# A change to a kernel

A Trainium2 kernel in Tile. Each change is traced through the code before it is run; then its result is given, and at the end why.

## The inputs

From the reference program:

~~~python
D_MODEL = 4096
BATCH = 1
SEQ = 256
DEPTH = 2
N_MEM = 256
REC_WIDTH = 3 * D_MODEL // 4
XA_HEADS = 4
XA_HEAD_DIM = D_MODEL // (4 * XA_HEADS)
XA_WIDTH = XA_HEADS * XA_HEAD_DIM
IN_WIDTH = 2 * REC_WIDTH + 2 * XA_WIDTH
MIX_WIDTH = REC_WIDTH + XA_WIDTH
S5_GROUP = 16
S5_GROUPS = REC_WIDTH // S5_GROUP
S5_STATE = 64
S5_DT_MIN = 1e-3
S5_DT_MAX = 1e-1
LRU_BLOCK = 256
LRU_BLOCKS = REC_WIDTH // LRU_BLOCK
LRU_C = 8.0
CONV_W = 4
N_MIXERS = 2
N_A = (DEPTH + 1) // 2
N_B = DEPTH // 2
EPS = 1e-6
kernel_name = 'hybrid_s5_rglru_memxattn_sandwich'
~~~

The reference program's inputs, by name, type and shape:

~~~text
x: float32 [1, 256, 4096]
mem: float32 [1, 256, 4096]
w_in: float32 [2, 4096, 8192]
w_kv: float32 [2, 4096, 2048]
w_out: float32 [2, 4096, 4096]
pre_norm: float32 [2, 4096]
post_norm: float32 [2, 4096]
mem_norm: float32 [2, 4096]
s5_lam_re: float32 [1, 192, 64]
s5_lam_im: float32 [1, 192, 64]
s5_log_step: float32 [1, 192]
s5_b_re: float32 [1, 192, 64, 16]
s5_b_im: float32 [1, 192, 64, 16]
s5_c_re: float32 [1, 192, 16, 64]
s5_c_im: float32 [1, 192, 16, 64]
s5_d: float32 [1, 3072]
s5_w_glu: float32 [1, 3072, 3072]
s5_b_glu: float32 [1, 3072]
lru_conv_w: float32 [1, 4, 3072]
lru_conv_b: float32 [1, 3072]
lru_w_a: float32 [1, 12, 256, 256]
lru_b_a: float32 [1, 12, 256]
lru_w_x: float32 [1, 12, 256, 256]
lru_b_x: float32 [1, 12, 256]
lru_lam: float32 [1, 3072]
~~~

## The kernel

This version passes the check below. Parts that the changes do not touch are left out, as marked.

~~~python
from collections import deque
from contextlib import ExitStack
import numpy as np
import concourse.bass as bass
import concourse.tile as tile
from concourse import mybir
from concourse._compat import with_exitstack
from concourse.masks import make_identity
F32 = mybir.dt.float32
F32R = mybir.dt.float32r
I32 = mybir.dt.int32
AF = mybir.ActivationFunctionType
ALU = mybir.AluOpType
PSUM = bass.MemoryType.PSUM
DRAM = bass.MemoryType.DRAM
D = 4096
T = 256
E = 3072
XA = 1024
EPS = 1e-6
KD = D // 128
KE = E // 128
KX = XA // 128
NT = 96
BT = 48
TH = T // 2
MAGIC = 12582912.0
SM = {}
_o = 0
for _n, _w in (("pre", 2 * KD), ("post", 2 * KD), ("memg", 2 * KD), ("d", KE), ("bglu", KE),
               ("cw", 4 * KE), ("cb", KE), ("ba", KE), ("bx", KE), ("lam", KE)):
    SM[_n] = (_o, _w)
    _o += _w
SM_W = _o
def size(ap):
    n = 1
    for s in ap.shape[1:]:
        n *= s
    return n
class Trunk:
    def __init__(self, ctx, tc, I, out):
        self.tc, self.nc, self.I, self.out = tc, tc.nc, I, out
# ... lines 43 to 47 left out
        self.step = -6
        self.side = deque()
        self.steps = []
# ... lines 51 to 54 left out
    def _dve(self, c, n=512):
        self.dve_t += c
        if n <= 128 and self.pen:
            if self.pieces:
                self.fill()
            else:
                self.dve_t += self.pen
    def tt(self, out, a, b, op):
        self._dve(1.04 * size(out) + 70, size(out))
        self.nc.vector.tensor_tensor(out=out, in0=a, in1=b, op=op)
    def add(self, out, a, b):
        self.tt(out, a, b, ALU.add)
    def sub(self, out, a, b):
        self.tt(out, a, b, ALU.subtract)
    def mul(self, out, a, b):
        self.tt(out, a, b, ALU.mult)
    def stt(self, out, a, s, b, op0, op1):
        self._dve(1.04 * size(out) + 130, size(out))
        self.nc.vector.scalar_tensor_tensor(out=out, in0=a, scalar=s, in1=b, op0=op0, op1=op1)
    def ts(self, out, a, s1, op0, s2=None, op1=None):
        self._dve(0.55 * size(out) + 70, size(out))
        if op1 is None:
            self.nc.vector.tensor_scalar(out=out, in0=a, scalar1=s1, scalar2=None, op0=op0)
        else:
            self.nc.vector.tensor_scalar(out=out, in0=a, scalar1=s1, scalar2=s2, op0=op0, op1=op1)
    def vcopy(self, out, a):
        self._dve(0.7 * size(out) + 70)
        self.nc.vector.tensor_copy(out=out, in_=a)
    def recip(self, out, a):
        self._dve(7 * size(out) + 70)
        self.nc.vector.reciprocal(out=out, in_=a)
    def act(self, out, a, f=AF.Identity, **kw):
        self.act_t += 0.86 * size(out) + 110
        self.nc.scalar.activation(out=out, in_=a, func=f, **kw)
    def acopy(self, out, a):
        self.act_t += 0.86 * size(out) + 110
        self.nc.scalar.copy(out=out, in_=a)
    def mm(self, out, lhsT, rhs, start, stop, cost):
        self.pe_t += cost
        self.nc.tensor.matmul(out, lhsT=lhsT, rhs=rhs, start=start, stop=stop)
    def dma(self, out, in_):
        out, in_ = (a.bitcast(F32) if a.dtype == F32R else a for a in (out, in_))
        self.nc.sync.dma_start(out=out, in_=in_)
    def fill(self):
        if self.pieces:
            self.pieces.popleft()()
    def at(self, k, fn):
        self.due.setdefault(max(k, self.step + self.late), deque()).append(fn)
    def hook(self, i, fn):
        self.hooks.setdefault(i, []).append(fn)
    def setup(self):
        tc, ctx = self.tc, self.ctx
        P = lambda name, bufs, **kw: ctx.enter_context(tc.tile_pool(name=name, bufs=bufs, **kw))
        self.cpool = P("const", 1)
        self.wraw = P("wraw", 3)
        self.whi = P("whi", 6)
        self.wlo = P("wlo", 6)
        self.big = P("big", 1)
        self.ev = P("ev", 3)
        self.stp = P("st", 2)
        self.ps_acc = P("psacc", 4, space=PSUM)
        self.ps_x = P("psx", 3, space=PSUM)
        self.ps_m = P("psm", 1, space=PSUM)
        self.pm = self.ps_m.tile([128, 2, T], F32, name="pm")
        self.dram = P("dram", 1, space=DRAM)
        dt = lambda n, s, d=F32: self.dram.tile(s, d, name=n, tag=n)
# ... lines 121 to 125 left out
        self.sil = dt("sil", [KE, 128, T])
# ... lines 127 to 129 left out
        self.qd = [dt(f"qd{i}", [KX, 128, T]) for i in range(2)]
        self.sq = [dt(f"sqd{i}", [KX, 128, T]) for i in range(2)]
        self.kd = [dt(f"kd{i}", [KX, 128, T]) for i in range(2)]
        self.vd = [dt(f"vd{i}", [2, 128, XA]) for i in range(2)]
        c = self.cpool
        self.sm = c.tile([128, SM_W], F32, name="sm")
        self.ones = c.tile([128, 128], F32, name="ones")
        self.ident = c.tile([128, 128], F32, name="ident")
        self.n4sp = c.tile([128, KE], F32, name="n4sp")
        self.acc = c.tile([128, 2, T], F32, name="acc")
        self.rbx = c.tile([128, T], F32, name="rbx")
        self.rbm = c.tile([128, T], F32, name="rbm")
        self.colm = c.tile([128, 2], F32, name="colm")
        self.nc.vector.memset(self.ones, 1.0)
        make_identity(self.nc, self.ident)
    def small(self, name, i, n=1):
        o = SM[name][0] + i
        return self.sm[:, o:o + n]
    def acc_square(self, src, first):
        sq = self.stp.tile([128, 2, T], F32, name="sq", tag="sq", bufs=1)
        self.act(sq, src, AF.Square)
        if first:
            self.vcopy(self.acc, sq)
        else:
            self.add(self.acc, self.acc, sq)
    def rstd(self, rb, col, when, then=None):
        nc = self.nc
        st = {}
        def s0():
            ps = self.pm[:, 0, :]
            st["ps"] = ps
            for n in range(2):
                for j in range(2):
                    self.mm(ps[:, n:n + 1], self.acc[:, j, n * 128:n * 128 + 128], self.ones[:, 0:1],
                            j == 0, j == 1, 100)
        def s1():
            v = self.stp.tile([128, 8], F32, name="nv", tag="nv", bufs=2)
            st["v"] = v
            self.ts(v[:, 0:2], st["ps"][:, 0:2], 1.0 / D, ALU.mult, EPS, ALU.add)
            self.act(v[:, 2:4], v[:, 0:2], AF.Sqrt)
            self.act_t += 2700
        def s2():
            v = st["v"]
            self.recip(v[:, 4:6], v[:, 2:4])
            self.mul(v[:, 6:8], v[:, 4:6], v[:, 4:6])
            self.mul(v[:, 6:8], v[:, 6:8], v[:, 0:2])
            self.ts(v[:, 6:8], v[:, 6:8], -0.5, ALU.mult, 1.5, ALU.add)
            self.mul(col, v[:, 4:6], v[:, 6:8])
            dg = self.ev.tile([128, T], F32, name="dg", tag="e1")
            st["dg"] = dg
            for n in range(2):
                self.ts(dg[:, n * 128:n * 128 + 128], self.ident, col[:, n:n + 1], ALU.mult)
        def s3():
            ps = self.pm[:, 0, :]
            st["ps2"] = ps
            for n in range(2):
                self.mm(ps[:, n * 128:n * 128 + 128], self.ones, st["dg"][:, n * 128:n * 128 + 128],
                        True, True, 220)
        def s4():
            if rb is not None:
                self.vcopy(rb, st["ps2"])
            if then is not None:
                then()
        for i, f in zip((1, 2, 3, 5, 6), (s0, s1, s2, s3, s4)):
            self.at(when + i, f)
    def prep(self, src, gain, layer, dst, ks, square=False, last=False, rb=None, col=None):
        st = self.stp.tile([128, 2, T], F32, name="st", tag="st")
        for j, k in enumerate(ks):
            self.dma(st[:, j, :], src[k])
        def go():
            for j, k in enumerate(ks):
                g = self.small(gain, layer * KD + k)
                self.act(dst[:, 0, k, :], st[:, j, :], AF.Identity, scale=g)
                self.stt(dst[:, 1, k, :], st[:, j, :], g, dst[:, 0, k, :].bitcast(F32), ALU.mult, ALU.subtract)
            if square:
                self.acc_square(st, ks[0] == 0)
                if last:
                    self.rstd(rb, col, self.step + 1)
        return go
    def prep_phase(self, start, src, gain, layer, dst, square=False, rb=None, col=None, spacing=1):
        def load(c):
            if c >= KD // 2:
                return
            f = self.prep(src, gain, layer, dst(), (2 * c, 2 * c + 1), square, c == KD // 2 - 1, rb, col)
            def go():
                f()
                load(c + 2)
            self.hook(start + int(c * spacing), go)
        self.hook(start - 3, lambda: load(0))
        self.hook(start - 2, lambda: load(1))
    def add_phase(self, w, nm, ks, operand, evac, mc=4, kc=2, vproj=False, ready=lambda kg: True, m0=0,
                  whole=False):
        nkg = len(ks) // kc
        for mg in range(nm // mc):
            grp = {}
            for kg in range(nkg):
                self.steps.append(dict(w=w, idx=mg * nkg + kg, mg=mg, kg=kg, nkg=nkg, grp=grp, mc=mc, kc=kc,
                                       ks=ks[kg * kc:kg * kc + kc], operand=operand, evac=evac, v=vproj, m0=m0, whole=whole,
                                       ready=(lambda mg=mg, kg=kg: mg > 0 or ready(kg))))
    def load_w(self, i):
        if not 0 <= i < len(self.steps):
            return
        s = self.steps[i]
        raw = self.wraw.tile([128, 1024], F32, name="raw", tag="raw")
        self.dma(raw, s["w"][s["idx"]])
        s["raw"] = raw
    def split_w(self, i):
# ... lines 237 to 239 left out
        raw = s.pop("raw")
        s["hi"], s["lo"] = [], []
        for h in range(2):
            hi = self.whi.tile([128, 512], F32R, name="hi", tag="hi")
            lo = self.wlo.tile([128, 512], F32R, name="lo", tag="lo")
# ... lines 245 to 248 left out
            for j in range(np_):
                def piece(j=j, h=h, hi=hi, lo=lo, n=512 // np_):
                    c = slice(j * n, j * n + n)
                    r = slice(h * 512 + j * n, h * 512 + j * n + n)
                    self.sub(lo[:, c], raw[:, r], hi[:, c].bitcast(F32))
                self.pieces.append(piece)
    def mm_step(self, i):
        s = self.steps[i]
        if "custom" in s:
            s["custom"](s)
            return
        hi, lo = s["hi"], s["lo"]
        X = s["operand"]()
        grp, mc, kc = s["grp"], s["mc"], s["kc"]
        if s["kg"] == 0:
            if s["v"]:
                grp["acc"] = [self.ps_acc.tile([128, 512], F32, name="acc", tag="acc") for _ in range(2)]
            else:
                grp["acc"] = [self.ps_acc.tile([128, 2, T], F32, name="acc", tag="acc") for _ in range(mc // 2)]
        end = s["kg"] == s["nkg"] - 1
        order = [(kk, range(mc)) for kk in range(kc)]
        if end and not s["v"]:
            order = [(kk, (m,)) for m in range(mc) for kk in range(kc)]
        for kk, ms in order:
            k = s["ks"][kk]
            first = s["kg"] == 0 and kk == 0
            last = end and kk == kc - 1
            xh, xl = X[:, 0, k, :], X[:, 1, k, :]
            if s["v"]:
                wh, wl = hi[kk], lo[kk]
                for n in range(2):
                    a = grp["acc"][n]
                    r = slice(n * 128, n * 128 + 128)
                    self.mm(a, xh[:, r], wh, first, False, 217)
                    self.mm(a, xl[:, r], wh, False, False, 217)
                    self.mm(a, xh[:, r], wl, False, last, 217)
            else:
                for m in ms:
                    a = grp["acc"][m // 2][:, m % 2, :]
                    h, c = (kk * mc + m) // 4, (kk * mc + m) % 4 * 128
                    wh, wl = hi[h][:, c:c + 128], lo[h][:, c:c + 128]
                    self.mm(a, wh, xh, first and m % 2 == 0, False, 109)
                    self.mm(a, wh, xl, False, False, 109)
                    self.mm(a, wl, xh, False, last and m % 2 == 1, 109)
        if s["kg"] == s["nkg"] - 1:
            acc = grp["acc"]
            if s["v"]:
                for n in range(2):
                    self.at(self.step + 1 + 2 * n, lambda n=n: s["evac"](s["m0"] + s["mg"], n, acc[n]))
            else:
                if s["whole"]:
                    self.at(self.step + 1, lambda: s["evac"](s["mg"] * mc, acc, 0))
                for m in range(0 if s["whole"] else mc):
                    self.at(self.step + 1 + (max(0, m - 1) if mc != 4 else m), lambda m=m: s["evac"](s["m0"] + s["mg"] * mc + m, acc[m // 2][:, m % 2, :]))
        del s["hi"], s["lo"]
    def run_side(self):
        while self.side and self.dve_t < self.pe_t and self.act_t < self.pe_t:
            self.late = 1
            try:
                if next(self.side[0]) == "wait":
                    return
            except StopIteration:
                self.side.popleft()
            finally:
                self.late = 0
# ... lines 314 to 341 left out
    def e(self, tag, dt=F32):
        return self.ev.tile([128, T], dt, name=tag, tag=tag)
    def ev_u0(self, m, ps):
        u = self.e("e1")
        v = lambda t: t.rearrange("p (t e) -> p e t", e=2)
        self.mul(u.rearrange("p (e t) -> p e t", e=2), v(ps), v(self.rbx))
        def c():
            self.dma(self.uF[m], u)
            self.done.add(("u", m))
        self.at(self.step + 2, c)
    def ev_silu(self, dst):
        def f(m, ps):
            g, sg, o = self.e("e1"), self.e("e2"), self.e("e3")
            self.mul(g, ps, self.rbx)
            self.act(sg, g, AF.Sigmoid)
            self.at(self.step + 1, lambda: self.mul(o, g, sg))
            self.at(self.step + 2, lambda: self.dma(dst[m], o))
        return f
    def ev_row(self, dst, rb):
        def f(m, ps):
            o = self.e("e1")
            self.mul(o, ps, rb)
            self.at(self.step + 2, lambda: self.dma(dst[m], o))
        return f
    def ev_v(self, dst, tag="sq"):
        def f(half, n, ps):
            o = self.stp.tile([128, 2, T], F32, name=tag, tag=tag, bufs=1 if tag == "sq" else 2).rearrange("p a b -> p (a b)")
            self.act(o, ps, AF.Identity, scale=self.colm[:, n:n + 1])
            self.dma(dst[n, :, half * 512:half * 512 + 512], o)
        return f
    def put_mixed(self, X, k, y):
        self.acopy(X[:, 0, k, :], y)
        self.at(self.step + 1, lambda: self.sub(X[:, 1, k, :], y, X[:, 0, k, :].bitcast(F32)))
    def ev_glu(self, m, ps):
        st = self.stp.tile([128, 2, T], F32, name="st", tag="st")
        self.dma(st[:, 0, :], self.gF[m])
        self.dma(st[:, 1, :], self.sil[m])
        sg, y = self.e("e1"), self.e("e2")
        self.act(sg, ps, AF.Sigmoid, bias=self.small("bglu", m))
        def b():
            self.mul(y, sg, st[:, 0, :])
            self.mul(y, y, st[:, 1, :])
            self.put_mixed(self.B, m, y)
        self.at(self.step + 1, b)
    def ev_out(self, layer, m, accs, i, out, last):
        ps = accs[i]
        sq = self.stp.tile([128, 2, T], F32, name="sq", tag="sq", bufs=1)
        self.act(sq, ps, AF.Square)
        for j in range(2):
            out(m + j, ps[:, j, :], self.small("post", layer * KD + m + j))
        def b():
            if m == 0:
                self.vcopy(self.acc, sq)
            else:
                self.add(self.acc, self.acc, sq)
            if i == 0:
                self.ev_out(layer, m + 2, accs, 1, out, last)
            elif m == KD - 2:
                last()
        self.at(self.step + 1, b)
    def ev_out0(self, m, accs, i):
        def out(k, ps, g):
            o = self.e(("e1", "e2")[k % 2])
            self.act(o, ps, AF.Identity, scale=g)
            self.at(self.step + 2, lambda: self.dma(self.og[k], o))
        def last():
            self.rstd(self.rbx, self.colm2, self.step, then=self.boundary)
            self.boundary_begin()
            self.boundary_load(0)
            self.boundary_load(1)
        self.ev_out(0, m, accs, i, out, last)
    def boundary_begin(self):
        self.bdctx = ExitStack()
        self.bd = self.bdctx.enter_context(self.tc.tile_pool(name="bd", bufs=3))
        self.bdl = {}
    def boundary_load(self, c):
        if c >= KD // 2:
            return
        o = self.bd.tile([128, 2, T], F32, name="bo", tag="bo", bufs=2)
        for j in range(2):
            self.dma(o[:, j, :], self.og[2 * c + j])
        self.bdl[c] = o
    def boundary(self):
        self.B = self.big.tile([128, 2, KD, T], F32R, name="Bhn", tag="B")
        rb = self.rbx.unsqueeze(1).to_broadcast([128, 2, T])
        for c in range(KD // 2):
            r = {}
            def f0(c=c, r=r):
                o = self.bdl.pop(c)
                h = self.bd.tile([128, 2, T], F32, name="bh", tag="bh", bufs=4)
                r["h"] = h
                self.mul(h, o, rb)
                self.nc.gpsimd.dma_start(out=h, in_=self.I["x"][2 * c:2 * c + 2].rearrange("k p t -> p k t"),
                                         accum_op=ALU.add)
                self.boundary_load(c + 2)
            def f1(c=c, r=r):
                for j in range(2):
                    k = 2 * c + j
                    self.act(self.B[:, 0, k, :], r["h"][:, j, :], AF.Identity, scale=self.small("pre", KD + k))
                r["sq"] = self.bd.tile([128, 2, T], F32, name="bs", tag="bs", bufs=1)
                self.act(r["sq"], r["h"], AF.Square)
# ... lines 443 to 460 left out
    def set_rb(self):
        self.rbx = self.rbx2
        self.bdctx.close()
        self.lru_begin()
    def ev_g1(self, m, ps):
        st = self.stp.tile([128, 2, T], F32, name="st", tag="st")
        self.dma(st[:, 0, :], self.hs[m])
        g, sg = self.e("e1"), self.e("e2")
        self.mul(g, ps, self.rbx)
        self.act(sg, g, AF.Sigmoid)
        def b():
            self.mul(g, g, sg)
            self.mul(g, g, st[:, 0, :])
            self.put_mixed(self.A, m, g)
        self.at(self.step + 1, b)
    def ev_out1(self, m, accs, i):
        if m == 0:
            self.fin = self.big.tile([128, 2, KD, T], F32, name="Bfin", tag="B")
        def out(k, ps, g):
            self.act(self.fin[:, 0, k, :], ps, AF.Identity, scale=g)
            self.dma(self.fin[:, 1, k, :], self.h1[k])
        self.ev_out(1, m, accs, i, out, lambda: self.rstd(None, self.colm2, self.step, then=self.final))
    def final(self):
        k0 = 0
# ... lines 485 to 496 left out
    def poly(self, p, x, cs):
        self.ts(p, x, cs[0], ALU.mult, cs[1], ALU.add)
        for i, c in enumerate(cs[2:]):
            self.mul(p, p, x)
            self.fill()
            self.ts(p, p, c, ALU.add)
            self.fill()
            if i % 2:
                yield
# ... lines 506 to 581 left out
    def s5(self):
        I, at = self.I, self.at
        es = ExitStack()
        sp = es.enter_context(self.tc.tile_pool(name="s5", bufs=2))
        X0 = self.big.tile([128, 16384], F32, name="Bs5", tag="B")
        XN = BT * 2 * (TH + 1)
        X = X0[:, 0:XN].rearrange("p (n c t) -> p n c t", n=BT, c=2)
        tail = lambda o, n: X0[:, XN + o:XN + o + n]
        cf = sp.tile([128, 6 * NT], F32, name="cf", bufs=1)
        ar, ai, kr, nki, k2r, nk2i = (cf[:, i * NT:(i + 1) * NT] for i in range(6))
        A2 = sp.tile([128, NT, 2, 2], F32, name="A2", bufs=1)
# ... lines 593 to 644 left out
        d0s = [sp.tile([128, 128], F32, name=f"d0{i}", tag=f"d0{i}", bufs=1) for i in range(2)]
        W = [sp.tile([128, 1024], F32, name=f"W{i}", tag=f"W{i}", bufs=1) for i in range(2)] + [tail(2560, 1024)]
        W = [w.rearrange("p (i j c q) -> p i j c q", i=2, j=2, c=2) for w in W]
# ... lines 648 to 651 left out
        ps = self.ps_x.tile([128, 2, T], F32, name="psa", tag="x")
# ... lines 653 to 660 left out
        for f in self.s5_a_b(X0[:, 4096:], 0, KE // 2):
            yield f() if f else "wait"
        for _ in range(3):
            yield "wait"
        self.ab = deque(self.s5_a_b(tail(0, 3072), 12, 6) + self.s5_a_b(tail(0, 3072), 18, 6))
        self.nc.gpsimd.memset(X[:, :, :, 0:1], 0.0)
        st = {}
        def x_load(ct, w, u):
            u = u.rearrange("p (i t) -> p i t", i=2)
            src = self.uF[ct].rearrange("(i j c) (e t) -> j e c i t", i=2, j=2, e=2)
            for e, b in enumerate((self.bD, I["s5b"])):
                bv = b.rearrange("(i j c) t k q -> j t c i k q", i=2, j=2)
                for j in range(2):
                    r = slice(64 * j + 32 * e, 64 * j + 32 * e + 32)
                    self.dma(w[r, :, j], bv[j, ct])
                    self.dma(u[r], src[j, e])
            st["x", ct] = (w, u, self.step)
        def x_mm(blk, ct):
            w, u, _ = st.pop(("x", ct))
            for i in range(2):
                ps = self.ps_x.tile([128, 2, 2, TH], F32, name="psx", tag="x")
                for j in range(2):
                    for c in range(2):
                        self.mm(ps[:, j, c, :], w[:, i, j, c, :], u[:, i, :], True, True, 218)
                n = 4 * ct - blk * BT + 2 * i
                self.acopy(X[:, n:n + 2, :, 1:], ps)
        v4 = lambda t: t.rearrange("p (c j m) -> p c j m", c=2, j=4)
        def y_load(ct, part):
            s = st.setdefault(ct, {})
            if part == 0:
                s["craw"] = v4(tail(1536 + 256 * (ct % 2), 256))
                self.dma(s["craw"], I["s5c"][ct])
            elif part == 1:
                s["b2"] = v4(tail(2048 + 256 * (ct % 2), 256))
                self.dma(s["b2"], I["s5b2"][ct])
            else:
                s["u"] = sp.tile([128, T], F32, name="u", tag="u")
                self.dma(s["u"], self.uF[ct])
        def y_coef(ct):
            s = st[ct]
            P = v4(tail(3584, 256))
            Q = v4(sp.tile([128, 256], F32, name="cQ", tag="cQ", bufs=1))
            g = self.nc.gpsimd
            for i, (re, im) in enumerate(((kr, nki), (k2r, nk2i))):
                C = v4(tail(2560 + 512 * (ct % 2) + 256 * i, 256))
# ... lines 706 to 711 left out
        def d0_mm(ct):
            s = st[ct]
            d = self.pm[:, 0, 0:32]
            for k in range(2):
                for j in range(4):
                    self.mm(d[32 * j:32 * j + 32], s["b2"][:, k, j, :], s["C", 0][:, k, j, :], k == 0, k == 1, 66)
        def d0_copy(ct):
            d = d0s[ct % 2]
            for j in range(4):
                r = slice(32 * j, 32 * j + 32)
                self.acopy(d[r, r], self.pm[r, 0, 0:32])
# ... lines 723 to 735 left out
        def y_tasks(blk, ct, S):
# ... lines 737 to 740 left out
            def f3():
                self.stt(y.rearrange("p (t e) -> p e t", e=2), s["u"].rearrange("p (e t) -> p e t", e=2),
                         self.small("d", ct), s["y"], ALU.mult, ALU.add)
            def f4():
                self.act(w, y, AF.Square)
                self.act(w, w, AF.Identity, scale=0.044715, bias=self.ones[:, 0:1])
            def f8():
                r["h"] = sp.tile([128, T], F32R, name="gh", tag="gh", bufs=1)
                self.acopy(r["h"], y)
            def f9():
                gl = sp.tile([128, T], F32R, name="gl", tag="gl", bufs=1)
                self.sub(gl, y, r["h"].bitcast(F32))
                self.dma(self.gF[ct], y)
                self.dma(self.gHL[0, ct], r["h"])
                self.dma(self.gHL[1, ct], gl)
                self.done.add(("g", ct))
                del st[ct]
# ... lines 758 to 771 left out
        for blk in range(NT // BT):
# ... lines 773 to 790 left out
            for t in range(1, TH):
                m = sp.tile([128, BT, 2, 2], F32, name="m", tag="m")
# ... lines 793 to 808 left out
            S = self.step + 6
# ... lines 810 to 814 left out
    def s5_a_b(self, region, t0, n):
        tt = slice(t0, t0 + n)
        A, B, P, Q = (region[:, 128 * n * i:128 * n * i + 128 * n].rearrange("p (t k q) -> p t k q", k=2, q=64)
# ... lines 818 to 823 left out
        def load():
            self.dma(B, self.I["s5bc"][:, tt])
            for j, g, r in rows:
                self.dma(A[r].rearrange("p t k q -> p t (k q)"),
                         a5[j, g, tt].unsqueeze(0).to_broadcast([16, n, 128]))
        def add(h):
            self.sub(P[:, h, 0], P[:, h, 0], Q[:, h, 1])
            self.fill()
            self.add(P[:, h, 1], P[:, h, 1], Q[:, h, 0])
        def store():
            for j, g, r in rows:
                self.dma(b5[j, g, g, :, tt], P[r])
# ... lines 836 to 838 left out
    def seqfill(self):
        if self.pieces:
            self.fill()
        else:
            self._dve(130)
    def attention(self, layer, X):
        es = ExitStack()
        ap = es.enter_context(self.tc.tile_pool(name=f"att{layer}", bufs=2))
        L = {}
        def load(h):
            if h >= 4:
                return
            q = ap.tile([128, 2, T], F32, name="q", tag="q")
            k = ap.tile([128, 2, T], F32, name="k", tag="k")
            v = ap.tile([128, 2, T], F32, name="v", tag="v")
            s = ap.tile([128, 2, T], F32, name="s", tag="s")
            for j in range(2):
                self.dma(q[:, j], self.qd[layer][2 * h + j])
                self.dma(k[:, j], self.kd[layer][2 * h + j])
                self.dma(s[:, j], self.sq[layer][2 * h + j])
                self.dma(v[:, j], self.vd[layer][j, :, h * 256:h * 256 + 256])
            L[h] = (q, k, v, s)
        load(0)
        for _ in range(3):
            yield "wait"
        for h in range(4):
            load(h + 1)
            q, k, v, s = L.pop(h)
            ps = self.ps_x.tile([128, 2, T], F32, name="pss", tag="x")
# ... lines 868 to 871 left out
            p = ap.tile([128, 2, T], F32, name="p", tag="p", bufs=1)
            sc = ap.tile([128, 8], F32, name="sc", tag="sc")
# ... lines 874 to 888 left out
            pT = ap.tile([128, 2, T], F32, name="pT", tag="pT", bufs=1)
            pst = self.ps_x.tile([128, 2, T], F32, name="pst", tag="x")
# ... lines 891 to 899 left out
            pso = self.ps_x.tile([128, 2, T], F32, name="pso", tag="x")
# ... lines 901 to 912 left out
    def lru_setup(self):
        lam = self.small("lam", 0, KE)
        lp = self.lp
        s = [lp.tile([128, KE], F32, name=f"ls{i}", tag=f"ls{i}", bufs=1) for i in range(6)]
        ki = lp.tile([128, KE], I32, name="lki", tag="lki", bufs=1)
# ... lines 918 to 935 left out
    def lru_begin(self):
        self.lpctx = ExitStack()
        self.lp = self.lpctx.enter_context(self.tc.tile_pool(name="lru", bufs=2))
        self.side.append(self.lru_setup())
    def lru_block(self, b, G):
        lp, at = self.lp, self.at
        L = self.lru[b] = {}
        cw = lambda t, m: self.small("cw", t * KE + m)
        def load():
            L["u"] = lp.tile([128, 2, T], F32, name="u", tag="u", bufs=1)
            for j in range(2):
                self.dma(L["u"][:, j], self.uF[2 * b + j])
        def c0():
            L["xc"] = lp.tile([128, 2, T], F32, name="xc", tag="xc")
            for j in range(2):
                m = 2 * b + j
                self.act(L["xc"][:, j], L["u"][:, j], AF.Identity, scale=cw(3, m), bias=self.small("cb", m))
        def c1(j):
            xc, u = L["xc"][:, j], L["u"][:, j]
            for s in (1, 2, 3):
                self.stt(xc[:, s:], u[:, :T - s], cw(3 - s, 2 * b + j), xc[:, s:], ALU.mult, ALU.add)
                self.fill()
        def c2():
            L["xhl"] = lp.tile([128, 2, 2, T], F32R, name="xhl", tag="xhl", bufs=1)
            self.acopy(L["xhl"][:, 0], L["xc"])
        def c3():
            self.sub(L["xhl"][:, 1], L["xc"], L["xhl"][:, 0].bitcast(F32))
        def g0(m):
            i = 2 * b + m
            if m == 0:
                L["r"] = lp.tile([128, 2, T], F32, name="r", tag="r", bufs=1)
                L["ig"] = lp.tile([128, 2, T], F32, name="ig", tag="ig", bufs=1)
            r, ig = L["r"][:, m], L["ig"][:, m]
            self.act(r, L["ps"][0][:, m], AF.Sigmoid, bias=self.small("ba", i))
            self.act(ig, L["ps"][1][:, m], AF.Sigmoid, bias=self.small("bx", i))
            self.act(r, r, AF.Tanh, scale=self.n4sp[:, i:i + 1])
        def g1():
            L["q"] = lp.tile([128, 2, T], F32, name="q", tag="q", bufs=1)
            self.ts(L["q"], L["r"], -1.0, ALU.mult, 1.0, ALU.add)
            self.mul(L["xc"], L["ig"], L["xc"])
        def g2():
            self.act(L["ig"], L["r"], AF.Sqrt, scale=-1.0)
            self.act_t += 2700
            self.recip(L["q"][:, 0], L["q"][:, 0])
        def g3():
            self.recip(L["q"][:, 1], L["q"][:, 1])
        def g4():
            L["a"] = lp.tile([128, 2, T], F32, name="a", tag="a", bufs=1)
            self.stt(L["a"], L["r"], 1.0, L["q"], ALU.add, ALU.mult)
            self.fill()
            self.stt(L["ig"], L["q"], 2.0, L["ig"], ALU.mult, ALU.mult)
        def g5():
            self.nc.vector.memset(L["ig"][:, :, 0:1], 1.0)
            self.fill()
            self.mul(L["xc"], L["xc"], L["ig"])
        def g6():
            for m in range(2):
                self._dve(480)
                self.nc.vector.tensor_tensor_scan(out=L["r"][:, m], data0=L["a"][:, m], data1=L["xc"][:, m],
                                                  initial=0.0, op0=ALU.mult, op1=ALU.add)
        def g7():
            for m in range(2):
                self.dma(self.hs[2 * b + m], L["r"][:, m])
            del self.lru[b]
# ... lines 1000 to 1004 left out
    def gate_step(self, s):
        L = self.lru[s["idx"]]
        hi, lo = s["hi"], s["lo"]
        ps = [self.ps_x.tile([128, 2, T], F32, name="psg", tag="x") for _ in range(2)]
# ... lines 1009 to 1022 left out
    def build(self):
        I, nc = self.I, self.nc
        self.setup()
        c = self.cpool
        self.colm2 = c.tile([128, 2], F32, name="colm2")
        self.rbx2 = c.tile([128, T], F32, name="rbx2")
        self.dma(self.sm, I["small"])
        self.act(self.colm2, self.ones[:, 0:2])
        self.A = self.big.tile([128, 2, KD, T], F32R, name="A", tag="A")
        allk = list(range(KD))
        A, B = (lambda: self.A), (lambda: self.B)
        self.lru = {}
        mark = {}
        self.add_phase(I["w_u0a"], 8, allk, A, self.ev_u0, mc=8, kc=1)
        self.add_phase(I["w_u0b"], 4, allk, A, self.ev_u0, mc=2, kc=4, m0=8)
        self.add_phase(I["w_u0c"], KE - 12, allk, A, self.ev_u0, m0=12)
        self.add_phase(I["w_g0"], KE, allk, A, self.ev_silu(self.sil))
        self.add_phase(I["w_gq0"], KX, allk, A, self.ev_silu(self.sq[0]))
        self.add_phase(I["w_q0"], KX, allk, A, lambda m, ps: self.ev_row(self.qd[0], self.rbx)(m, ps))
        mark["k0"] = len(self.steps)
        self.add_phase(I["w_k0"], KX, allk, A, self.ev_row(self.kd[0], self.rbm))
        self.add_phase(I["w_v0"], KX, allk, A, self.ev_v(self.vd[0]), vproj=True)
        mark["k1"] = len(self.steps)
        self.add_phase(I["w_k1"], KX, allk, A, self.ev_row(self.kd[1], self.rbm))
        mark["glu"] = len(self.steps)
        self.add_phase(I["w_glu"], KE, list(range(KE)), A, self.ev_glu,
                       ready=lambda kg: ("gload", 2 * kg + 1) in self.done)
        mark["out0"] = len(self.steps)
        self.add_phase(I["w_out0"], KD, list(range(KE, KD)) + list(range(KE)), B, self.ev_out0, whole=True,
                       ready=lambda kg: ("att", 0) in self.done)
        mark["v1"] = len(self.steps)
        self.add_phase(I["w_v1"], KX, allk, A, self.ev_v(self.vd[1], "st"), vproj=True)
        mark["u1"] = len(self.steps)
        late = deque()
        def ev_u1(m, ps):
            late.append((m, ps))
            if len(late) == 1:
                self.at(self.step, turn)
        def turn():
            if self.rbx is self.rbx2:
                self.ev_row(self.uF, self.rbx)(*late.popleft())
            if late:
                self.at(self.step + 1, turn)
        self.add_phase(I["w_u1"], KE, allk, B, ev_u1)
        self.add_phase(I["w_gq1"], KX, allk, B, self.ev_silu(self.sq[1]))
        self.add_phase(I["w_q1"], KX, allk, B, lambda m, ps: self.ev_row(self.qd[1], self.rbx)(m, ps))
        mark["gate1"] = len(self.steps)
        self.add_phase(I["w_g1"], KE, allk, B, self.ev_g1)
        gates = [mark["u1"] + 46 + 13 * b for b in range(12)]
        for b in range(12):
            self.steps.insert(gates[b], dict(w=I["w_lru"], idx=b, custom=self.gate_step, ready=lambda: True))
            self.hook(gates[b] - 12, lambda b=b: self.lru_block(b, self.step + 12))
        mark["out1"] = len(self.steps)
        self.add_phase(I["w_out1"], KD, list(range(KE, KD)) + list(range(KE)), A, self.ev_out1, whole=True,
                       ready=lambda kg: ("att", 1) in self.done)
        self.prep_phase(-1, I["x"], "pre", 0, A, True, self.rbx, self.colm2, spacing=1.5)
        self.prep_phase(mark["k0"] - 14, I["mem"], "memg", 0, A, True, self.rbm, self.colm)
        self.prep_phase(mark["k1"] - 14, I["mem"], "memg", 1, A)
        def load_g(k):
            if ("gload", k) in self.done:
                return
            self.done.add(("gload", k))
            for s in range(2):
                self.dma(self.A[:, s, k, :], self.gHL[s, k])
        def try_g(k):
            if ("gload", k) in self.done:
                return
            if ("g", k) in self.done:
                load_g(k)
            else:
                self.at(self.step + 1, lambda: try_g(k))
        for k in range(KE):
            self.hook(mark["glu"] - 16 + k // 2 + 2, lambda k=k: try_g(k))
        def start_B():
            self.B = self.big.tile([128, 2, KD, T], F32R, name="Bmix", tag="B")
        def att0():
            start_B()
            while ("v", 0) not in self.done:
                yield "wait"
            yield from self.attention(0, B)
        self.side.append(self.s5())
        self.side.append(att0())
        def mem1():
            self.prep_phase(mark["out0"] + 8, I["mem"], "memg", 1, A, spacing=2)
        self.hook(mark["out0"] + 4, mem1)
        self.hook(mark["k1"] + 8, lambda: self.done.add(("v", 0)))
        def att1_begin():
            self.lpctx.close()
            self.side.append(self.attention(1, A))
# ... lines 1112 to 1114 left out
        self.mark = mark
        self.run()
@with_exitstack
def kernel_body(ctx: ExitStack, tc: tile.TileContext, I: dict, out: bass.AP):
    with tc.manual_schedule():
        Trunk(ctx, tc, I, out).build()
def lay(w, mc=4, kc=2):
    K, M = w.shape
    a = w.reshape(K // 128 // kc, kc, 128, M // 128 // mc, mc, 128).transpose(3, 0, 2, 1, 4, 5)
    return np.ascontiguousarray(a).reshape(-1, 128, kc * mc * 128)
def cols(v):
    return np.ascontiguousarray(v.reshape(-1, 128).T)
def layout(i):
    A = {k: np.asarray(v) for k, v in i.items()}
    r = {}
    r["x"] = np.ascontiguousarray(A["x"][0].T).reshape(KD, 128, T)
    r["mem"] = np.ascontiguousarray(A["mem"][0].T).reshape(KD, 128, T)
    for l in range(2):
        w = A["w_in"][l]
        if l == 0:
            r["w_u0a"] = lay(w[:, :1024], 8, 1)
            r["w_u0b"] = lay(w[:, 1024:1536], 2, 4)
            r["w_u0c"] = lay(w[:, 1536:E])
        else:
            r["w_u1"] = lay(w[:, :E])
        r[f"w_g{l}"] = lay(w[:, E:2 * E])
        r[f"w_q{l}"] = lay(w[:, 2 * E:2 * E + XA])
        r[f"w_gq{l}"] = lay(w[:, 2 * E + XA:])
        kv = A["w_kv"][l]
        r[f"w_k{l}"] = lay(kv[:, :XA])
        r[f"w_v{l}"] = lay(kv[:, XA:])
        o = A["w_out"][l]
        r[f"w_out{l}"] = lay(np.concatenate([o[E:], o[:E]], axis=0))
    r["w_glu"] = lay(A["s5_w_glu"][0])
    ga = np.stack([A["lru_w_a"][0], A["lru_w_x"][0]], axis=1)
    ga = ga.reshape(12, 2, 2, 128, 2, 128).transpose(0, 3, 1, 2, 4, 5)
    r["w_lru"] = np.ascontiguousarray(ga).reshape(12, 128, 1024)
    parts = {"pre": cols(A["pre_norm"]), "post": cols(A["post_norm"]), "memg": cols(A["mem_norm"]),
             "d": cols(A["s5_d"]), "bglu": cols(A["s5_b_glu"]), "cw": cols(A["lru_conv_w"]),
             "cb": cols(A["lru_conv_b"]), "ba": cols(A["lru_b_a"]), "bx": cols(A["lru_b_x"]),
# ... lines 1155 to 1176 left out
def build_nc(arrays):
    import concourse.bacc as _bacc
    nc = _bacc.Bacc("TRN2", target_bir_lowering=False, num_devices=1)
    I = {}
    for name, a in arrays.items():
        I[name] = nc.dram_tensor(f"in_{name}", a.shape, mybir.dt.from_np(a.dtype), kind="ExternalInput").ap()
    out = nc.dram_tensor("out_0", (KD, 128, T), F32, kind="ExternalOutput").ap()
    with tile.TileContext(nc) as tc:
        kernel_body(tc, I, out)
    return nc
def kernel(**inputs):
    from concourse.bass_utils import run_bass_kernel_spmd as _run
    arrays = layout(inputs)
    nc = build_nc(arrays)
    r = _run(nc, [{f"in_{k}": v for k, v in arrays.items()}], core_ids=[0])
    o = np.asarray(r.results[0]["out_0"])
    return np.ascontiguousarray(o.reshape(D, T).T).reshape(1, T, D)
~~~

## The check

Each version is built for the chip and then run in the instruction-level simulator with its race detector on. The run must end, and the outputs must be finite and agree with the reference within bounds. A version can fail by a data race, a semaphore race, a deadlock, NaN or inf, wrong values, a read of memory that it has not written, or a refusal by the build. The simulator fills memory that was never written with NaN and refuses most reads of bytes that still belong to an earlier tile. Tile gives a tile its slot at its first write; tiles of one tag take their slots in the order in which the code first writes them, while other ready work may be reordered; a deadlock over slots is found when the kernel is built.

## Change 1, to the kernel above

~~~diff
--- before.py
+++ after.py
@@ -32,6 +32,13 @@
     SM[_n] = (_o, _w)
     _o += _w
 SM_W = _o
+SHAPE = {"n8": (8, 1), "n4": (4, 2), "w2": (2, 4), "v": (4, 2)}
+def blocks(nm, form=None, n=0):
+    return ([(0, n, form)] if form else []) + [(n, nm - n, "w2")]
+FORMS = {"u0": blocks(KE, "n8", 8), "g0": blocks(KE), "gq0": blocks(KX), "q0": blocks(KX),
+         "k0": blocks(KX, "n4", 4), "v0": [(0, KX, "v")], "k1": blocks(KX, "n4", 4),
+         "glu": blocks(KE, "n4", 4), "out0": blocks(KD), "v1": [(0, KX, "v")],
+         "u1": blocks(KE, "n4", 8), "gq1": blocks(KX), "q1": blocks(KX), "g1": blocks(KE), "out1": blocks(KD)}
 def size(ap):
     n = 1
     for s in ap.shape[1:]:
@@ -217,15 +224,23 @@
             self.hook(start + int(c * spacing), go)
         self.hook(start - 3, lambda: load(0))
         self.hook(start - 2, lambda: load(1))
-    def add_phase(self, w, nm, ks, operand, evac, mc=4, kc=2, vproj=False, ready=lambda kg: True, m0=0,
-                  whole=False):
-        nkg = len(ks) // kc
-        for mg in range(nm // mc):
-            grp = {}
-            for kg in range(nkg):
-                self.steps.append(dict(w=w, idx=mg * nkg + kg, mg=mg, kg=kg, nkg=nkg, grp=grp, mc=mc, kc=kc,
-                                       ks=ks[kg * kc:kg * kc + kc], operand=operand, evac=evac, v=vproj, m0=m0, whole=whole,
-                                       ready=(lambda mg=mg, kg=kg: mg > 0 or ready(kg))))
+    def add_phase(self, name, operand, evac, ks=None, whole=False, ready=lambda kg: True):
+        idx = 0
+        first = True
+        w = self.I["w_" + name]
+        for m0, nm, form in FORMS[name]:
+            mc, kc = SHAPE[form]
+            kk = ks or list(range(KD))
+            nkg = len(kk) // kc
+            for mg in range(nm // mc):
+                grp = {}
+                for kg in range(nkg):
+                    self.steps.append(dict(w=w, idx=idx, m=m0 + mg * mc, kg=kg, nkg=nkg, grp=grp, mc=mc, kc=kc,
+                                           ks=kk[kg * kc:kg * kc + kc], operand=operand, evac=evac, form=form,
+                                           whole=whole,
+                                           ready=(lambda kg=kg: ready(kg)) if first else (lambda: True)))
+                    idx += 1
+                first = False
     def load_w(self, i):
         if not 0 <= i < len(self.steps):
             return
@@ -259,48 +274,74 @@
             return
         hi, lo = s["hi"], s["lo"]
         X = s["operand"]()
-        grp, mc, kc = s["grp"], s["mc"], s["kc"]
+        grp, mc, kc, form = s["grp"], s["mc"], s["kc"], s["form"]
+        wide = form == "w2"
         if s["kg"] == 0:
-            if s["v"]:
-                grp["acc"] = [self.ps_acc.tile([128, 512], F32, name="acc", tag="acc") for _ in range(2)]
-            else:
-                grp["acc"] = [self.ps_acc.tile([128, 2, T], F32, name="acc", tag="acc") for _ in range(mc // 2)]
+            n = 2 if form == "v" else mc if wide else mc // 2
+            grp["acc"] = [self.ps_acc.tile([128, 2, T], F32, name="acc", tag="acc") for _ in range(n)]
+        acc = grp["acc"]
         end = s["kg"] == s["nkg"] - 1
         order = [(kk, range(mc)) for kk in range(kc)]
-        if end and not s["v"]:
+        if end and form != "v":
             order = [(kk, (m,)) for m in range(mc) for kk in range(kc)]
         for kk, ms in order:
             k = s["ks"][kk]
             first = s["kg"] == 0 and kk == 0
             last = end and kk == kc - 1
             xh, xl = X[:, 0, k, :], X[:, 1, k, :]
-            if s["v"]:
+            if form == "v":
                 wh, wl = hi[kk], lo[kk]
                 for n in range(2):
-                    a = grp["acc"][n]
+                    a = acc[n].rearrange("p a b -> p (a b)")
                     r = slice(n * 128, n * 128 + 128)
                     self.mm(a, xh[:, r], wh, first, False, 217)
                     self.mm(a, xl[:, r], wh, False, False, 217)
                     self.mm(a, xh[:, r], wl, False, last, 217)
-            else:
-                for m in ms:
-                    a = grp["acc"][m // 2][:, m % 2, :]
-                    h, c = (kk * mc + m) // 4, (kk * mc + m) % 4 * 128
-                    wh, wl = hi[h][:, c:c + 128], lo[h][:, c:c + 128]
+                continue
+            for m in ms:
+                h, c = (kk * mc + m) // 4, (kk * mc + m) % 4 * 128
+                wh, wl = hi[h][:, c:c + 128], lo[h][:, c:c + 128]
+                if wide:
+                    a = acc[m]
+                    self.mm(a, wh, X[:, :, k, :], first, False, 211)
+                    self.mm(a[:, 1, :], wl, xh, False, last, 105)
+                else:
+                    a = acc[m // 2][:, m % 2, :]
                     self.mm(a, wh, xh, first and m % 2 == 0, False, 109)
                     self.mm(a, wh, xl, False, False, 109)
                     self.mm(a, wl, xh, False, last and m % 2 == 1, 109)
-        if s["kg"] == s["nkg"] - 1:
-            acc = grp["acc"]
-            if s["v"]:
-                for n in range(2):
-                    self.at(self.step + 1 + 2 * n, lambda n=n: s["evac"](s["m0"] + s["mg"], n, acc[n]))
+        if end:
+            self.evacuate(s, acc)
+        del s["hi"], s["lo"]
+    def evacuate(self, s, acc):
+        m0, mc, evac = s["m"], s["mc"], s["evac"]
+        if s["form"] == "v":
+            for n in range(2):
+                self.at(self.step + 1 + 2 * n, lambda n=n: evac(m0 // 4, n, acc[n].rearrange("p a b -> p (a b)")))
+        elif s["form"] == "w2":
+            t = self.ev.tile([128, 2, T], F32, name="e0", tag="e0", bufs=1)
+            for m in range(mc):
+                self.at(self.step + 1 + (0 if s["whole"] else 2 * m), lambda m=m: self.acopy(t[:, m, :], acc[m][:, 1, :]))
+            def add(m):
+                self.add(t[:, m, :], t[:, m, :], acc[m][:, 0, :])
+            def both():
+                add(0)
+                add(1)
+                evac(m0, [t], 0)
+            def one(m):
+                add(m)
+                evac(m0 + m, t[:, m, :])
+            if s["whole"]:
+                self.at(self.step + 2, both)
             else:
-                if s["whole"]:
-                    self.at(self.step + 1, lambda: s["evac"](s["mg"] * mc, acc, 0))
-                for m in range(0 if s["whole"] else mc):
-                    self.at(self.step + 1 + (max(0, m - 1) if mc != 4 else m), lambda m=m: s["evac"](s["m0"] + s["mg"] * mc + m, acc[m // 2][:, m % 2, :]))
-        del s["hi"], s["lo"]
+                for m in range(mc):
+                    self.at(self.step + 2 + 2 * m, lambda m=m: one(m))
+        elif s["whole"]:
+            self.at(self.step + 1, lambda: evac(m0, acc, 0))
+        else:
+            for m in range(mc):
+                self.at(self.step + 1 + (max(0, m - 3) if mc != 4 else m),
+                        lambda m=m: evac(m0 + m, acc[m // 2][:, m % 2, :]))
     def run_side(self):
         while self.side and self.dve_t < self.pe_t and self.act_t < self.pe_t:
             self.late = 1
@@ -351,7 +392,8 @@
         self.at(self.step + 2, c)
     def ev_silu(self, dst):
         def f(m, ps):
-            g, sg, o = self.e("e1"), self.e("e2"), self.e("e3")
+            g, sg = self.e("e1"), self.e("e2")
+            o = self.ev.tile([128, T], F32, name="e3", tag="e3", bufs=2)
             self.mul(g, ps, self.rbx)
             self.act(sg, g, AF.Sigmoid)
             self.at(self.step + 1, lambda: self.mul(o, g, sg))
@@ -394,8 +436,8 @@
                 self.vcopy(self.acc, sq)
             else:
                 self.add(self.acc, self.acc, sq)
-            if i == 0:
-                self.ev_out(layer, m + 2, accs, 1, out, last)
+            if i + 1 < len(accs):
+                self.ev_out(layer, m + 2, accs, i + 1, out, last)
             elif m == KD - 2:
                 last()
         self.at(self.step + 1, b)
@@ -886,7 +928,7 @@
                 self.ts(p[:, l, :], p[:, l, :], sc[:, 6 + l:7 + l], ALU.mult)
             yield "wait"
             yield "wait"
-            pT = ap.tile([128, 2, T], F32, name="pT", tag="pT", bufs=1)
+            pT = p
             pst = self.ps_x.tile([128, 2, T], F32, name="pst", tag="x")
             for n in range(2):
                 for l in range(2):
@@ -1029,29 +1071,26 @@
         self.dma(self.sm, I["small"])
         self.act(self.colm2, self.ones[:, 0:2])
         self.A = self.big.tile([128, 2, KD, T], F32R, name="A", tag="A")
-        allk = list(range(KD))
         A, B = (lambda: self.A), (lambda: self.B)
         self.lru = {}
         mark = {}
-        self.add_phase(I["w_u0a"], 8, allk, A, self.ev_u0, mc=8, kc=1)
-        self.add_phase(I["w_u0b"], 4, allk, A, self.ev_u0, mc=2, kc=4, m0=8)
-        self.add_phase(I["w_u0c"], KE - 12, allk, A, self.ev_u0, m0=12)
-        self.add_phase(I["w_g0"], KE, allk, A, self.ev_silu(self.sil))
-        self.add_phase(I["w_gq0"], KX, allk, A, self.ev_silu(self.sq[0]))
-        self.add_phase(I["w_q0"], KX, allk, A, lambda m, ps: self.ev_row(self.qd[0], self.rbx)(m, ps))
+        self.add_phase("u0", A, self.ev_u0)
+        self.add_phase("g0", A, self.ev_silu(self.sil))
+        self.add_phase("gq0", A, self.ev_silu(self.sq[0]))
+        self.add_phase("q0", A, lambda m, ps: self.ev_row(self.qd[0], self.rbx)(m, ps))
         mark["k0"] = len(self.steps)
-        self.add_phase(I["w_k0"], KX, allk, A, self.ev_row(self.kd[0], self.rbm))
-        self.add_phase(I["w_v0"], KX, allk, A, self.ev_v(self.vd[0]), vproj=True)
+        self.add_phase("k0", A, self.ev_row(self.kd[0], self.rbm))
+        self.add_phase("v0", A, self.ev_v(self.vd[0]))
         mark["k1"] = len(self.steps)
-        self.add_phase(I["w_k1"], KX, allk, A, self.ev_row(self.kd[1], self.rbm))
+        self.add_phase("k1", A, self.ev_row(self.kd[1], self.rbm))
         mark["glu"] = len(self.steps)
-        self.add_phase(I["w_glu"], KE, list(range(KE)), A, self.ev_glu,
+        self.add_phase("glu", A, self.ev_glu, ks=list(range(KE)),
                        ready=lambda kg: ("gload", 2 * kg + 1) in self.done)
         mark["out0"] = len(self.steps)
-        self.add_phase(I["w_out0"], KD, list(range(KE, KD)) + list(range(KE)), B, self.ev_out0, whole=True,
+        self.add_phase("out0", B, self.ev_out0, ks=list(range(KE, KD)) + list(range(KE)), whole=True,
                        ready=lambda kg: ("att", 0) in self.done)
         mark["v1"] = len(self.steps)
-        self.add_phase(I["w_v1"], KX, allk, A, self.ev_v(self.vd[1], "st"), vproj=True)
+        self.add_phase("v1", A, self.ev_v(self.vd[1], "st"))
         mark["u1"] = len(self.steps)
         late = deque()
         def ev_u1(m, ps):
@@ -1063,20 +1102,20 @@
                 self.ev_row(self.uF, self.rbx)(*late.popleft())
             if late:
                 self.at(self.step + 1, turn)
-        self.add_phase(I["w_u1"], KE, allk, B, ev_u1)
-        self.add_phase(I["w_gq1"], KX, allk, B, self.ev_silu(self.sq[1]))
-        self.add_phase(I["w_q1"], KX, allk, B, lambda m, ps: self.ev_row(self.qd[1], self.rbx)(m, ps))
+        self.add_phase("u1", B, ev_u1)
+        self.add_phase("gq1", B, self.ev_silu(self.sq[1]))
+        self.add_phase("q1", B, lambda m, ps: self.ev_row(self.qd[1], self.rbx)(m, ps))
         mark["gate1"] = len(self.steps)
-        self.add_phase(I["w_g1"], KE, allk, B, self.ev_g1)
+        self.add_phase("g1", B, self.ev_g1)
         gates = [mark["u1"] + 46 + 13 * b for b in range(12)]
         for b in range(12):
             self.steps.insert(gates[b], dict(w=I["w_lru"], idx=b, custom=self.gate_step, ready=lambda: True))
             self.hook(gates[b] - 12, lambda b=b: self.lru_block(b, self.step + 12))
         mark["out1"] = len(self.steps)
-        self.add_phase(I["w_out1"], KD, list(range(KE, KD)) + list(range(KE)), A, self.ev_out1, whole=True,
+        self.add_phase("out1", A, self.ev_out1, ks=list(range(KE, KD)) + list(range(KE)), whole=True,
                        ready=lambda kg: ("att", 1) in self.done)
         self.prep_phase(-1, I["x"], "pre", 0, A, True, self.rbx, self.colm2, spacing=1.5)
-        self.prep_phase(mark["k0"] - 14, I["mem"], "memg", 0, A, True, self.rbm, self.colm)
+        self.prep_phase(mark["k0"] - 6, I["mem"], "memg", 0, A, True, self.rbm, self.colm)
         self.prep_phase(mark["k1"] - 14, I["mem"], "memg", 1, A)
         def load_g(k):
             if ("gload", k) in self.done:
@@ -1092,7 +1131,7 @@
             else:
                 self.at(self.step + 1, lambda: try_g(k))
         for k in range(KE):
-            self.hook(mark["glu"] - 16 + k // 2 + 2, lambda k=k: try_g(k))
+            self.hook(mark["glu"] - 8 + k // 4 + 2, lambda k=k: try_g(k))
         def start_B():
             self.B = self.big.tile([128, 2, KD, T], F32R, name="Bmix", tag="B")
         def att0():
@@ -1129,23 +1168,15 @@
     r = {}
     r["x"] = np.ascontiguousarray(A["x"][0].T).reshape(KD, 128, T)
     r["mem"] = np.ascontiguousarray(A["mem"][0].T).reshape(KD, 128, T)
+    W = {"glu": A["s5_w_glu"][0]}
     for l in range(2):
-        w = A["w_in"][l]
-        if l == 0:
-            r["w_u0a"] = lay(w[:, :1024], 8, 1)
-            r["w_u0b"] = lay(w[:, 1024:1536], 2, 4)
-            r["w_u0c"] = lay(w[:, 1536:E])
-        else:
-            r["w_u1"] = lay(w[:, :E])
-        r[f"w_g{l}"] = lay(w[:, E:2 * E])
-        r[f"w_q{l}"] = lay(w[:, 2 * E:2 * E + XA])
-        r[f"w_gq{l}"] = lay(w[:, 2 * E + XA:])
-        kv = A["w_kv"][l]
-        r[f"w_k{l}"] = lay(kv[:, :XA])
-        r[f"w_v{l}"] = lay(kv[:, XA:])
-        o = A["w_out"][l]
-        r[f"w_out{l}"] = lay(np.concatenate([o[E:], o[:E]], axis=0))
-    r["w_glu"] = lay(A["s5_w_glu"][0])
+        w, kv, o = A["w_in"][l], A["w_kv"][l], A["w_out"][l]
+        W[f"u{l}"], W[f"g{l}"] = w[:, :E], w[:, E:2 * E]
+        W[f"q{l}"], W[f"gq{l}"] = w[:, 2 * E:2 * E + XA], w[:, 2 * E + XA:]
+        W[f"k{l}"], W[f"v{l}"] = kv[:, :XA], kv[:, XA:]
+        W[f"out{l}"] = np.concatenate([o[E:], o[:E]], axis=0)
+    for n, w in W.items():
+        r["w_" + n] = np.concatenate([lay(w[:, m * 128:(m + c) * 128], *SHAPE[f]) for m, c, f in FORMS[n]])
     ga = np.stack([A["lru_w_a"][0], A["lru_w_x"][0]], axis=1)
     ga = ga.reshape(12, 2, 2, 128, 2, 128).transpose(0, 3, 1, 2, 4, 5)
     r["w_lru"] = np.ascontiguousarray(ga).reshape(12, 128, 1024)
~~~

### Trace

1. The diff in order.
 - `SHAPE`, `blocks`, `FORMS`: block plan per phase, as (first m, count, form).
 - `add_phase`: a running `idx` and absolute `m`; `ready` kept only for the first group.
 - `mm_step`: new form `w2`, two PSUM tiles `acc` per group and a 512-column matmul.
 - `evacuate`: new tile `e0` (pool `ev`, one buffer, 2 KiB). The n8 spacing goes from `m - 1` to `m - 3`.
 - `ev_silu`: tag `e3` drops from 3 to 2 buffers.
 - `ev_out`: walks `len(accs)` tiles.
 - `attention`: `pT = p`.
 - `build`: phases by name; mem prep for k0 moves from -14 to -6; g loads move to `-8 + k // 4 + 2`.
 - `layout`: weights concatenated from `FORMS`.

2. Do step counts and weight indices agree? For w2, D=4096 gives 32/4 = 8 steps per 2 m, which is 4 per m. n4 gives 16 per 4 and n8 gives 32 per 8, also 4 per m. For glu, n4 takes 12 per 4 and w2 takes 6 per 2, both 3 per m. `lay` emits output group outermost, then k group, and the blocks are concatenated in `FORMS` order; `idx` runs in that order. u0 holds 8·4 + 16·4 = 96 rows on both sides. Each row is 128 x 1024, since mc·kc is 8 in all forms. Indices agree.

3. Slices of hi/lo. In w2, `h = (kk*2+m)//4`: kk=0, m=0 gives h=0, c=0; kk=3, m=1 gives 7, so h=1, c=384. This matches the (kc, mc, 128) layout. For n8, kk=0, m=7 gives h=1, c=384.

4. PSUM flags in w2. `acc[m]` is 2·256·4 = 2048 bytes, one bank. `self.mm(a, wh, X[:, :, k, :], first, ...)` writes all 512 columns and starts the bank. `a[:, 1, :]` then receives wl·xh with start false, on bits just set, so it adds. Per the Trainium skill's PSUM page, a start clears the whole bank on the written quadrants. Here each m owns its bank and only kk=0 of kg=0 starts, so nothing is lost. The halves hold wh·xh and wh·xl + wl·xh; their sum is the old three-term product. 512 output columns are the legal limit.

5. Reading the halves. ACT copies half 1 to `t` and DVE adds half 0 from PSUM to it. There is one PSUM input and an fp32 output in SBUF. Both are tracked accesses to tiles, one step apart. The stop flag absent on half 0 has no effect by the skill's account of `last_mm`.

6. `e0` with one buffer. A group ending at step i writes t at i+1 and i+3 and adds at i+2 and i+4. The next group ends at i+8 (i+6 in glu) and first writes at i+9 (i+7). Does a deferred reader hold t? Only `ev_u1` keeps `ps` in `late`. Its first 8 m are n4 and stay in PSUM; the first w2 add is at u1+41. The PSUM pool has four slots and the group at u1+32 needs two of the four used. `turn` pops one per step once `rbx2` is set. The time of `set_rb` lies in hidden lines, but the new n4 blocks keep the old demand up to u1+32.

7. Output phases. `both` at end+2 adds both halves and calls `evac(m0, [t], 0)`. With one tile, `i + 1 < 1` is false, and m = 30 reaches `last()` at end+3, as the second tile did before. m = 0 seeds `self.acc` and creates `Bfin`. Sums of squares cover m = 0, 2, ..., 30.

8. Mem prep at k0-6. q0's last w2 group reads k = 4j..4j+3 at k0-8+j. Chunk c (k = 2c, 2c+1) is overwritten at k0-6+c, after its read at k0-8+c//2. k0, being n4, reads chunk c at k0+c, after the write. Is `rbm` ready? Chunk 15 is at k0+9, `when` is k0+10, and s4 runs at k0+16. The first n4 group ends at k0+15 and evacuates m=0 at k0+16. s4 was appended to that deque at k0+9 and the evacuation at k0+15, so s4 is ahead if `run` pops from the front. The margin is zero steps but ordered. `run` is left out.

9. `self.pm` is shared by `rstd` and `d0_mm`. The shift moves rstd to k0+11..16. Whether a `d0_mm` is emitted between s0 and s1, or between s3 and s4, depends on `y_tasks` and `run`, which are left out.

10. g loads. k1's last group is w2 and reads 4j.. at glu-8+j; `load_g(k)` comes no earlier than glu-8+k//4+2, two steps later. glu's first block is n4 with kc=2, so `2 * kg + 1` still names its last k.

11. Late rows of the mix. glu m=23 is added at out0+3, its hi written at out0+4 and lo at out0+5. out0 reads k=23 at list index 31, so at step out0+7. g1 into out1 has the same distances. Ordered.

12. n8 evacuation with `e1` of 3 buffers. m = 0..3 all run at step 32; each `ev_u0` mul takes an `e1` and its DMA is issued two steps later, at 34. The fourth mul therefore waits for the first DMA. Can that close a cycle? The wait is DVE on SP. SP may have weight loads ahead of that DMA, and those wait for `raw` slots freed by DVE splits. If a load of step 33 needs a split emitted after the fourth mul, DVE and SP wait on each other. If splits run far enough ahead, nothing closes the loop. The old spacing put m=3 at 34, where the evacuation is also queued ahead of the DMA, so a DVE write waiting for a later SP read does occur there. The distance between `load_w` and `split_w` is in `run`, which is left out; no cycle follows from printed lines.

13. PSUM demand there: the w2 group at step 32 needs two tiles. m 0..3 at step 32 release exactly two, which fits the new `m - 3`.

14. `ev_silu` with 2 buffers of `e3`: for m=0 at s, `o` is written at s+1 and sent at s+2. m=1 starts at s+2 and writes its `o` at s+3. Each phase using it is w2. Closed.

15. `pT = p`: the transposes read p into the separate bank `pst`, and pT is written from it. If the copy follows all four transposes, the overwrite is harmless. Those lines are left out. The score scaling of p is before them.

16. Space: `e0` +2 KiB, `e3` -1 KiB, `pT` -2 KiB inside the attention pool. Net growth is 1 KiB elsewhere; the total cannot be formed.

17. Weighing: arithmetic, bank flags, A/B overwrite order and `e0` lifetimes close. The riskiest access is the fourth `e1` write at step 32, possible as a deadlock only under an unseen load distance. Next is `rbm` at k0+16, closed by `self.at(when + i, f)` being registered first. The forecast is that the version passes, with a slot deadlock as the main alternative.

Verdict before the run: it passes the check (chance of passing: 64 in 100).

### Result

The version deadlocked.

~~~text
DeadlockException: Deadlock detected!
Tile raw_1559 (needed by I-1560, InstDMACopy from kernel.py::104) is waiting for a slot of tag 'raw' (without tag= or offset=, a tile's tag is its name) of pool 'wraw' (bufs=3); all of that tag's slots are held by raw_1441, raw_1482, raw_1523.
Tile e1_1531 (needed by I-1532, InstTensorTensor from kernel.py::71) is waiting for a slot of tag 'e1' (without tag= or offset=, a tile's tag is its name) of pool 'ev' (bufs=3); all of that tag's slots are held by e1_1525, e1_1527, e1_1529.
Tile acc_1534 (needed by I-1537, InstMatmult from kernel.py::101) is waiting for a slot of tag 'acc' (without tag= or offset=, a tile's tag is its name) of pool 'psacc' (bufs=4); all of that tag's slots are held by acc_1533, acc_178, acc_179, acc_180.
Tile hi_1579 (needed by I-1581, InstTensorCopy from kernel.py::98) is waiting for a slot of tag 'hi' (without tag= or offset=, a tile's tag is its name) of pool 'whi' (bufs=6); all of that tag's slots are held by hi_1467, hi_1470, hi_1508, hi_1511, hi_1551, hi_1554.
If the tiles on a line above must be live at the same time, raise bufs= for their tag or give some of them another tag.
  line 1221, in kernel: nc = build_nc(arrays)
  line 1215, in build_nc: with tile.TileContext(nc) as tc:
~~~

## Trying a fix

Step 12 found it: `e1_1531` is the fourth multiply, behind `e1_1525`, `e1_1527` and `e1_1529`; their DMAs follow `raw_1559`. `acc_1534` needs the early multiplies, so the spacing stays. `ev_u0` needs more buffers; idle `e2` supplies them without added space.

~~~diff
--- before.py
+++ after.py
@@ -384,5 +384,5 @@
         return self.ev.tile([128, T], dt, name=tag, tag=tag)
     def ev_u0(self, m, ps):
-        u = self.e("e1")
+        u = self.e(("e1", "e2")[m % 2])
         v = lambda t: t.rearrange("p (t e) -> p e t", e=2)
         self.mul(u.rearrange("p (e t) -> p e t", e=2), v(ps), v(self.rbx))
~~~

At step 32 the four multiplies take two buffers of each tag; m=4 and m=5 take the third ones, and m=6 and m=7 follow the DMAs of step 34. Both accumulators for the w2 group are then released without a later load. No space is added. The remaining risks are faults hidden behind this one: the shared `pm`, the tight `rbm` order and left-out lines of the attention. Chance of passing: 72 in 100.

The patched version passed the check.

The run confirms that spreading the four multiplies over the buffers of two tags, with the spacing kept, removes the deadlock when the kernel is built; the patched version was not run on a chip. It cures the fault and gives up no part of the change. That `e2` is idle during `u0` and that `raw_1559` precedes the DMAs both rest partly on left-out lines. `FORMS` gives `n8` to no other phase, so no second place needs mending.

## Why change 1 failed

A step may write only as many evacuation tiles as its pool can supply without a DMA issued after it, when that DMA queues behind loads which need the stalled work. This follows from Tile's slot waits together with the issue order that `tc.manual_schedule()` fixes on each engine. Before the change, `max(0, m - 1)` put the fourth multiply in the step of the first DMA, and the next group, with `mc=2`, needed one accumulator, which m=0 and m=1 freed.

On a chip. The build stops while the instructions are being ordered, so no program exists and nothing reaches a chip.

The trace in hindsight. Step 12 reached the right place and stated the condition: "If a load of step 33 needs a split emitted after the fourth mul, DVE and SP wait on each other." It then closed with "no cycle follows from printed lines", without using the printed pool sizes. `P("wraw", 3)` has three raw slots, one per step of weights, and `P("whi", 6)`, with two hi tiles per step, holds three steps more. The run-ahead is bounded, and a stalled matmul in time stalls loads. Whether such a load is issued ahead of the first `e1` DMA still depends on the left-out `run`; the message, with `raw_1559` waiting, points to a load that is.

Step 13 went wrong: "m 0..3 at step 32 release exactly two, which fits the new `m - 3`." It counted the releases as if already done. The second release depends on the fourth `e1`, the very tile step 12 had found waiting. Joining the two steps makes the new group's matmuls wait on that multiply. Four multiplies in the first step against three buffers, where the old spacing had two, pointed at the change. The patched version keeps the releases of step 13 and makes them possible by giving the four multiplies enough buffers.

To carry over. When a change bunches evacuations, count the evacuation tiles written before the DMA that frees the first of them against the buffers of their tag. If they exceed it, follow the freeing DMA back through its queue to the weight loads and splits.
